# A change to a kernel

A Trainium2 kernel in raw Bass. Each change is traced through the code before it is run; then its result is given, and at the end why.

## The inputs

From the reference program:

~~~python
D_MODEL = 1024
BATCH = 1
SEQ = 256
DEPTH = 1
DEC_BATCH = 8
DEC_SEQ = 8
PAST_LEN = 1024
PAGE_SIZE = 128
SWA_HEADS = 8
SWA_KV_HEADS = 2
SWA_HEAD_DIM = 64
SWA_GROUP = SWA_HEADS // SWA_KV_HEADS
WINDOW = 128
SWA_BLOCK = 128
ATTN_SCALE = SWA_HEAD_DIM ** -0.5
GLA_HEADS = 4
GLA_DK = 64
GLA_DV = 128
GLA_GATE_RANK = 16
GLA_GATE_NORM = 16.0
GLA_CHUNK = 16
GLA_SCALE = GLA_DK ** -0.5
A_WIDTH = SWA_HEADS * SWA_HEAD_DIM
KV_WIDTH = SWA_KV_HEADS * SWA_HEAD_DIM
GLA_K_WIDTH = GLA_HEADS * GLA_DK
B_WIDTH = GLA_HEADS * GLA_DV
IN_SPLITS = (A_WIDTH, KV_WIDTH, KV_WIDTH, GLA_K_WIDTH, GLA_K_WIDTH, B_WIDTH, GLA_GATE_RANK, B_WIDTH, D_MODEL, D_MODEL)
IN_WIDTH = sum(IN_SPLITS)
N_EXPERTS = 32
TOP_K = 4
D_FF = D_MODEL
SWIGLU_ALPHA = 1.702
SWIGLU_LIMIT = 7.0
MOE_BLOCK = 128
NORM_EPS = 1e-5
QK_EPS = 1e-6
NEG_INF = -1e30
kernel_name = "hybrid_swa_sink_gla_moe_step"
_drawn_inputs = setup_inputs
def setup_inputs(seed: int = 0) -> dict:
    key = jax.random.key(seed)
    ks = jax.random.split(key, 32)
    def nrm(k, shape, scale):
        return jax.random.normal(k, shape, jnp.float32) * scale
    win = min(WINDOW, PAST_LEN)
    return {
        "x_prompt": nrm(ks[0], (BATCH, SEQ, D_MODEL), 1.0),
        "x_sample": nrm(ks[1], (DEC_BATCH, DEC_SEQ, D_MODEL), 1.0),
        "cache_swa_k": nrm(ks[2], (DEPTH, DEC_BATCH, win, SWA_KV_HEADS, SWA_HEAD_DIM), 1.0),
        "cache_swa_v": nrm(ks[3], (DEPTH, DEC_BATCH, win, SWA_KV_HEADS, SWA_HEAD_DIM), 1.0),
        "state_gla": nrm(ks[4], (DEPTH, DEC_BATCH, GLA_HEADS, GLA_DK, GLA_DV), 1.0),
        "norm1": 1.0 + nrm(ks[5], (DEPTH, D_MODEL), 0.01),
        "w_in": nrm(ks[6], (DEPTH, D_MODEL, IN_WIDTH), D_MODEL ** -0.5),
        "q_norm": 1.0 + nrm(ks[7], (DEPTH, SWA_HEAD_DIM), 0.01),
        "k_norm": 1.0 + nrm(ks[8], (DEPTH, SWA_HEAD_DIM), 0.01),
        "sinks": nrm(ks[9], (DEPTH, SWA_HEADS), 0.5),
        "w_gk": nrm(ks[10], (DEPTH, GLA_GATE_RANK, GLA_K_WIDTH), GLA_GATE_RANK ** -0.5),
        "b_gk": nrm(ks[11], (DEPTH, GLA_K_WIDTH), 0.01),
        "gla_norm": 1.0 + nrm(ks[12], (DEPTH, GLA_DV), 0.01),
        "w_a": nrm(ks[13], (DEPTH, A_WIDTH, D_MODEL), A_WIDTH ** -0.5),
        "w_b": nrm(ks[14], (DEPTH, B_WIDTH, D_MODEL), B_WIDTH ** -0.5),
        "w_o": nrm(ks[15], (DEPTH, D_MODEL, D_MODEL), D_MODEL ** -0.5),
        "norm2": 1.0 + nrm(ks[16], (DEPTH, D_MODEL), 0.01),
        "w_router": nrm(ks[17], (DEPTH, D_MODEL, N_EXPERTS), D_MODEL ** -0.5),
        "b_router": nrm(ks[18], (DEPTH, N_EXPERTS), 0.01),
        "w1": nrm(ks[19], (DEPTH, N_EXPERTS, D_MODEL, 2 * D_FF), D_MODEL ** -0.5),
        "b1": nrm(ks[20], (DEPTH, N_EXPERTS, 2 * D_FF), 0.01),
        "w2": nrm(ks[21], (DEPTH, N_EXPERTS, D_FF, D_MODEL), D_FF ** -0.5),
        "b2": nrm(ks[22], (DEPTH, N_EXPERTS, D_MODEL), 0.01),
    }
def setup_inputs(seed=0):
    import zlib
    import numpy as np
    out = dict(_drawn_inputs(seed))
    spreads = {}
    factors = {'q_norm': 7.651,
     'k_norm': 5.986,
     'sinks': 35.031,
     'b_gk': 13.007,
     'b1': 8.0,
     'b2': 8.0,
     'gla_norm': 2.897}
    for name, (base, spread) in spreads.items():
        noise = np.random.default_rng([zlib.crc32(name.encode()), seed]).standard_normal(out[name].shape)
        drawn = base * np.exp(spread * noise) if base else spread * noise
        out[name] = __import__('jax').numpy.asarray(drawn.astype(out[name].dtype))
    for name, factor in factors.items():
        out[name] = (out[name] * factor).astype(out[name].dtype)
    return out
~~~

## The kernel

This version passes the check below. Parts that the changes do not touch are left out, as marked.

~~~python
from contextlib import ExitStack
import numpy as np
import concourse.bass as bass
from concourse import mybir
F32 = mybir.dt.float32
I32 = mybir.dt.int32
U32 = mybir.dt.uint32
ALU = mybir.AluOpType
ACT = mybir.ActivationFunctionType
AX = mybir.AxisListType
P = 128
D = 1024
KD = D // P
PROMPT, NSEQ, TSEQ = 256, 8, 8
T = PROMPT + NSEQ * TSEQ
TILES = [(0, 128), (128, 128), (256, 64)]
# ... lines 17 to 19 left out
GH, GDK, GDV, RANK = 4, 64, 128, 16
PAIRS = GH // 2
CHUNK = 32
NCH = PROMPT // CHUNK
CPT = P // CHUNK
EXPERTS, TOPK, FF = 32, 4, 1024
SLOTS = 64
# ... lines 27 to 39 left out
ROOM_ORDER = [0, 12, 16, 4, 8]
ROOMS = len(ROOM_ORDER)
TILE_ORDER = [("k", 0)] + [("va", t) for t in range(3)] + [("q", j) for j in range(4)] \
    + [("qb", j) for j in range(2)] + [("kb", j) for j in range(2)] + [("glow", 0)] \
    + [("vb", t) for t in range(3)] + [("rb", j) for j in range(4)] \
    + [("ga", j) for j in range(8)] + [("gb", j) for j in range(8)]
FIRST_RB = 16
N_USES = ["n1_column", "vectors"] + [f"norm{j}" for j in range(5)] + ["keys"] + [f"attend{s}" for s in range(5)] \
    + [f"gkeys{t}" for t in range(3)] + [f"dv{h}" for h in range(GH)]
XY_USES = ["z"] + [f"scores{s}" for s in range(5)] + ["decays_p", "decays_s"] + [f"state{w}" for w in range(4)]
VW_USES = ["cache"] + [f"probs{s}" for s in range(5)] + ["gla_p", "gla_s"]
def use(uses, name):
    return uses.index(name) + 1
NORMED = [0, 4, 5, 6, 7]
def tiles_done(kind, j):
    return TILE_ORDER.index((kind, j)) + 1
def unit_done(m):
    last = [("va", 2), ("q", 3), ("q", 3), ("qb", 1), ("kb", 1), ("vb", 2), ("vb", 2)]
    return tiles_done(*last[m]) if m < len(last) else FIRST_RB + 2 * (m - 6)
CHUNKS = []
for _p in range(EXPERTS // 2):
    CHUNKS += [("w1", 2 * _p, h) for h in range(2)]
    if _p:
        CHUNKS += [("w2", 2 * _p - 1, 0)]
    CHUNKS += [("w1", 2 * _p + 1, h) for h in range(2)] + [("w2", 2 * _p, 0)]
CHUNKS += [("w2", EXPERTS - 1, 0)]
CHUNK_AT = {c: i for i, c in enumerate(CHUNKS)}
def halved(i):
    return i <= 3 * ROOMS or i >= len(CHUNKS) - 9
LANDED = {}
for _i in range(len(CHUNKS)):
    for _h in range(2 if halved(_i) else 1):
        LANDED[_i, _h] = 1 + max((n for (j, h), n in LANDED.items() if j % ROOMS == _i % ROOMS and h == _h), default=0)
# ... lines 73 to 79 stand in the diff
NCONST = _at
def constants():
    c = {n: np.zeros((P, w), np.float32) for n, (_, w) in CONST_AT.items()}
    p = np.arange(P)
    c["ident"][:] = np.eye(P)
    c["head_mean"][:] = (p[:, None] // HD == p[None] // HD) / HD
    c["dv_mean"][:] = 1.0 / GDV
    c["before"][:] = p[:, None] < p[None]
    c["ones"][:] = 1.0
    key = np.arange(2 * P)[None]
    c["band"][:] = np.where((key > p[:, None]) & (key <= p[:, None] + P), 0.0, NEG)
    seq, tok = p // 32, p % 8
    for half in range(2):
        key = np.arange(P)[None]
        old = key > tok[:, None]
        new = np.arange(NSEQ * TSEQ)[None]
        new = (new // TSEQ == (4 * half + seq)[:, None]) & (new % TSEQ <= tok[:, None])
        c["sample_mask"][:, 192 * half:192 * half + 192] = np.where(np.concatenate([old, new], 1), 0.0, NEG)
    c["gla_mask"][:] = (p[:, None] // CHUNK == p[None] // CHUNK) & (p[:, None] <= p[None])
# ... lines 99 to 105 stand in the diff
    c["slot"][:] = 1 + np.arange(SLOTS)
    c["expert"][:] = np.arange(EXPERTS)
    c["twin"][:] = p[:, None] % 64 == p[None] % 64
    c["before_s"][:64] = s[:, None] < p[None] % 64
    c["fold"][:] = p[:, None] % EXPERTS == np.arange(EXPERTS)[None]
    return np.concatenate([c[n] for n in CONST_AT], 1)
def layer(nc: bass.Bass, x_prompt, x_sample, cache_k, cache_v, state_gla, norm1, w_in, q_norm, k_norm,
          sinks, w_gk, b_gk, gla_norm, w_a, w_b, w_o, norm2, w_router, b_router, w1, b1, w2, b2, consts,
          y_prompt, y_sample, k_prompt, v_prompt, s_prompt, k_sample, v_sample, s_sample):
    with ExitStack() as ctx:
        def sb(name, shape, dt=F32):
            return ctx.enter_context(nc.sbuf_tensor(name, shape, dt))
        def sem(name):
            return ctx.enter_context(nc.semaphore(name))
        ring = sb("ring", [P, RING, 2048])
        cst = sb("cst", [P, NCONST])
        acc = sb("acc", [P, 3, D])
        region2 = sb("region2", [P, 3 * D])
        xnT = sb("xnT", [P, KD, T])
        hnT_flat = sb("hnT", [P, KD * T])
        hnT = hnT_flat[:, :].rearrange("p (k t) -> p k t", k=KD)
        oT = hnT_flat[:, 0:1280].rearrange("p (j t) -> p j t", j=GROUP)
        kT = hnT_flat[:, 1280:1600]
        vA = hnT_flat[:, 1600:1984].rearrange("p (t c) -> p t c", t=3)
        kTok = hnT_flat[:, 1984:2240].rearrange("p (a c) -> p a c", a=2)
        region_kv = ring[:, 12:14, :].rearrange("p a b -> p (a b)")
        region_q = region_kv[:, 0:2304]
        vB = region_kv[:, 2304:3840].rearrange("p (t c) -> p t c", t=3)
        region_g = ring[:, 14:18, :].rearrange("p a b -> p (a b)")
        rbT = region_g[:, 0:1280].rearrange("p (h t) -> p h t", h=GH)
# ... lines 136 to 138 left out
        qbT = ring[:, 18, 0:640].rearrange("p (j t) -> p j t", j=PAIRS)
        kbT = ring[:, 18, 640:1280].rearrange("p (j t) -> p j t", j=PAIRS)
        w_glow = ring[:, 18, 1280:1536].rearrange("p (k c) -> p k c", k=KD)
        wgk = ring[:, 18, 1536:1792]
        b1T = sb("b1T", [P, EXPERTS, 2, KF])
        w_rt = sb("w_rt", [P, KD, EXPERTS])
        b_rt = sb("b_rt", [P, EXPERTS])
        sinkc = sb("sinkc", [P, HEADS])
        sink_s = sb("sink_s", [P, KVH, GROUP])
        sinkr = sb("sinkr", [P, 3, 4])
        cols = sb("cols", [P, 21])
        n2_cols = sb("n2_cols", [P, KD])
        small = sb("small", [P, 64])
        dec = sb("dec", [P, PAIRS, NCH + NSEQ])
        sel = sb("sel", [P, 3, EXPERTS])
        gates = sb("gates", [P, 3, EXPERTS + 2])
        place = sb("place", [P, 3, EXPERTS + 2])
        most = sb("most", [1, 1], I32)
        def const(name, rows_=P):
            a, w = CONST_AT[name]
            return cst[0:rows_, a:a + w]
        ident = const("ident")
        late = ring[:, 4:6, :].rearrange("p a b -> p (a b)")
        ck = late[:, 0:1024].rearrange("p (b c) -> p b c", b=NSEQ)
        cv = late[:, 1024:2048].rearrange("p (b c) -> p b c", b=NSEQ)
        ckT = late[:, 2048:3072].rearrange("p (b c) -> p b c", b=NSEQ)
        S_at = late[:, 3072:4096]
        low = ring[:, 0:4, :].rearrange("p a b -> p (a b)")
        PT_ = PAIRS * T
        zb, lsp, B, D1, D2, q_in, k_in, q_out, k_out = (
            low[:, i * PT_:(i + 1) * PT_].rearrange("p (j t) -> p j t", j=PAIRS) for i in range(9))
        S_all = low[:, 9 * PT_:9 * PT_ + (NCH + 1) * 256].rearrange("p (c j v) -> p c j v", j=PAIRS, v=GDV)
        q_pair = low[:, 3 * PT_:5 * PT_].rearrange("p (a j t) -> p a j t", a=2, j=PAIRS)
        glT = low[:, 3 * PT_:3 * PT_ + T]
# ... lines 173 to 180 stand in the diff
        squares = scratch[:, 640:1280].rearrange("p (b t) -> p b t", b=2)
        rstd_qk = scratch[:, 1280:1920].rearrange("p (b t) -> p b t", b=2)
        S0 = scratch[:, 0:2048].rearrange("p (b j v) -> p b j v", b=NSEQ, j=PAIRS)
        rstd_row = hnT_flat[:, 2240:2240 + T]
        qT = region_q[:, 0:1024].rearrange("p (j t) -> p j t", j=4)
        qS = region_q[:, 1024:1280].rearrange("p (b j t) -> p b j t", b=NSEQ, j=4)
        pT = region_q[:, 1280:2304].rearrange("p (k h q) -> p k h q", k=2, h=4)
        S_new = region_q[:, 0:2048].rearrange("p (b j v) -> p b j v", b=NSEQ, j=PAIRS)
        norm1_row, rows = oT[0:8, 0, 0:P], oT[0:13, 1, 0:P]
        squares_o = xnT[:, 0:4, :]
        rstd_o = xnT[:, 4:8, :]
        moe = hnT_flat
        hn = region2[:, :].rearrange("p (t c) -> p t c", t=3)
        xeT = moe[:, 0:1024].rearrange("p (k s) -> p k s", k=KD)
        u_sb = moe[:, 1024:2048].rearrange("p (q c) -> p q c", q=2)
        xe = moe[:, 1024:2048]
        moe2 = xnT[:, :, :].rearrange("p a b -> p (a b)")
        y_sb = moe2[:, 0:D]
        b2r = [tile[0:EXPERTS, 2, 512:D] for tile in (acc, hn)]
        early = moe2[:, 0:2048]
        hT = moe2[:, 1024:2048].rearrange("p (s f t) -> p s f t", s=2, f=KF)
        glu = moe2[:, 2048:2560].rearrange("p (f t) -> p f t", f=KF)
        lin = moe[:, 2048:2560].rearrange("p (f t) -> p f t", f=KF)
        sig_flat = sb("sig", [P, KF * SLOTS])[:, :]
        sig = sig_flat.rearrange("p (f t) -> p f t", f=KF)
        masks = cst[:, CONST_AT["band"][0]:CONST_AT["slot"][0]]
        pick = masks[:, 0:384].rearrange("p (t s) -> p t s", t=3)
        gpickT = masks[:, 384:384 + T]
        gpick = masks[:, 704:1088].rearrange("p (t s) -> p t s", t=3)
        gateT = masks[0:EXPERTS, 384:384 + T]
# ... lines 211 to 220 left out
        ps = ctx.enter_context(nc.psum_tensor("ps", [P, 8, 512], F32))
        NB, XB, YB, VB_, WB = 3, 4, 5, 6, 7
# ... lines 223 to 234 left out
        n_ready, n_freed = sem("n_ready"), sem("n_freed")
        xy_ready, xy_freed = sem("xy_ready"), sem("xy_freed")
# ... lines 237 to 288 left out
        def _(sp):
            sp.dma_start(acc[:, 0, :], x_tile(0)).then_inc(x_in[0], 16)
            sp.dma_start(cst[:, 0:2 * P], consts[:, 0:2 * P]).then_inc(ident_in, 16)
            for t in (1, 2):
                sp.dma_start(acc[0:TILES[t][1], t, :], x_tile(t)).then_inc(x_in[t], 16)
# ... lines 294 to 318 left out
            sp.wait_ge(xy_freed, use(XY_USES, "state3"))
# ... lines 320 to 422 left out
        def _(pool):
            pool.dma_start(rows[0:8, :], norm2.rearrange("l (k p) -> (l k) p", p=P)).then_inc(rows_in, 16)
            for at, vector in ((10, q_norm), (11, k_norm)):
                pool.dma_start(rows[at:at + 1, :].rearrange("p (g d) -> p g d", g=KVH),
                               vector.unsqueeze(1).broadcast_to([1, KVH, HD])).then_inc(rows_in, 16)
# ... lines 428 to 435 left out
            pool.memset(vB[64:128, 2, :], 0.0).then_inc(pads_ready, 1)
# ... lines 437 to 447 left out
            for dst, src in ((k_sample, cache_k), (v_sample, cache_v)):
                pool.dma_start(dst[0, :, 0:P - TSEQ].rearrange("b w g d -> b w (g d)"),
                               src[0, :, TSEQ:P].rearrange("b w g d -> b w (g d)")).then_inc(stores, 16)
            pool.wait_ge(pj_freed, 8)
            pool.dma_start(v_prompt[0, 0].rearrange("w g d -> w (g d)"), vA[:, 1, :]).then_inc(stores, 16)
            for b in range(NSEQ):
                pool.dma_start(v_sample[0, b, P - TSEQ:P].rearrange("w g d -> w (g d)"),
                               vA[TSEQ * b:TSEQ * b + TSEQ, 2, :]).then_inc(stores, 16)
            pool.wait_ge(n_freed, use(N_USES, "keys"))
            pool.dma_start(k_prompt[0, 0].rearrange("w g d -> w (g d)"), kTok[:, 0, :]).then_inc(stores, 16)
            for b in range(NSEQ):
                pool.dma_start(k_sample[0, b, P - TSEQ:P].rearrange("w g d -> w (g d)"),
                               kTok[TSEQ * b:TSEQ * b + TSEQ, 1, :]).then_inc(stores, 16)
# ... lines 461 to 463 left out
            pool.wait_ge(xy_freed, use(XY_USES, "state3"))
# ... lines 465 to 470 left out
        def _(pe):
# ... lines 472 to 476 left out
            pe.transpose(ps[:, NB, T:T + 8], norm1_row[:, :], ident[0:8, 0:8]).then_inc(n_ready, 1)
            for t, (t0, r) in enumerate(TILES):
                pe.wait_ge(x_in[t], 16)
                for k in (0, 1, 2, 4, 5, 6, 7, 3):
                    if k == 3 and t == 0:
                        pe.wait_ge(n_freed, use(N_USES, "n1_column"))
                    pe.transpose(ps[:, k, t0:t0 + r], acc[0:r, t, P * k:P * k + P], ident[0:r, 0:r])
            for t, (_, r) in enumerate(TILES):
# ... lines 485 to 487 left out
            def vectors_to_columns():
                pe.wait_ge(rows_in, 16 * 5)
                take(N_USES, n_freed, "vectors")
                pe.transpose(ps[:, NB, 0:13], rows[:, :], ident[0:13, 0:13]).then_inc(n_ready, 1)
# ... lines 492 to 496 left out
            def project(n):
# ... lines 498 to 501 left out
                if kind in ("va", "vb"):
                    t0, r = TILES[j]
# ... lines 504 to 549 left out
            def norm_sum(j):
                take(N_USES, n_freed, f"norm{j}")
                pe.wait_ge(sq_ready, j + 1)
                pe.matmul(ps[:, NB, 0:T], const("head_mean"), squares[:, j % 2, :], start=True, stop=True
                          ).then_inc(n_ready, 1)
            def gate_logits():
                take(XY_USES, xy_freed, "z")
                pe.wait_ge(pj_freed, tiles_done("glow", 0))
                for j in range(PAIRS):
                    mm = pe.matmul(ps[:, XB + j, 0:T], wgk[:, P * j:P * j + P], glT[:, :], start=True, stop=True)
                mm.then_inc(xy_ready, 1)
            def cache_keys():
                take(VW_USES, vw_freed, "cache")
                pe.wait_ge(cache_in, 32)
                for b in range(NSEQ):
                    mm = pe.transpose(ps[:, VB_ + b // 4, P * (b % 4):P * (b % 4) + P], ck[:, b, :], ident)
                mm.then_inc(vw_ready, 1)
            def new_keys():
                take(N_USES, n_freed, "keys")
                pe.wait_ge(qk_done, 5)
                pe.transpose(ps[:, NB, 0:P], kT[:, P:2 * P], ident)
                pe.transpose(ps[0:64, NB, P:2 * P], kT[:, PROMPT:T], ident).then_inc(n_ready, 1)
            def scores(s):
                take(XY_USES, xy_freed, f"scores{s}")
# ... lines 574 to 582 left out
                else:
                    pe.wait_ge(vw_freed, 1)
                    for b in range(NSEQ):
# ... lines 586 to 591 left out
                mm.then_inc(xy_ready, 1)
# ... lines 593 to 605 left out
            def attend(s):
                take(N_USES, n_freed, f"attend{s}")
                pe.wait_ge(vw_freed, use(VW_USES, f"probs{s}"))
                outs = [ps[HD * g:HD * g + HD, NB, :] for g in range(KVH)]
# ... lines 610 to 616 left out
                else:
                    for hf in range(2):
                        for g in range(KVH):
                            pe.matmul(outs[g][:, P * hf:P * hf + P], vA[0:64, 2, HD * g:HD * g + HD], pT[0:64, 1, 2 * g + hf, :],
                                      start=True, stop=False, skip_group_check=True)
                        for q in range(4):
                            for g in range(KVH):
                                mm = pe.matmul(outs[g][:, P * hf + 32 * q:P * hf + 32 * q + 32],
                                               cv[:, 4 * hf + q, HD * g:HD * g + HD],
                                               pT[:, 0, 2 * g + hf, 32 * q:32 * q + 32],
                                               start=False, stop=(q == 3), skip_group_check=True)
                mm.then_inc(n_ready, 1)
            def decays(name, tiles):
                take(XY_USES, xy_freed, name)
                pe.wait_ge(gla_ops, 1)
                for t in tiles:
                    t0, r = TILES[t]
                    for j in range(PAIRS):
                        for a in range(2):
                            at = P * (2 * t + j) if t < 2 else 64 * j
                            mm = pe.matmul(ps[0:r, XB + a, at:at + r], k_in[64 * a:64 * a + 64, j, t0:t0 + r],
                                           q_in[64 * a:64 * a + 64, j, t0:t0 + r], start=True, stop=True)
                mm.then_inc(xy_ready, 1)
            def turn_keys(t):
                take(N_USES, n_freed, f"gkeys{t}")
                pe.wait_ge(gla_ops, 1)
                t0, r = TILES[t]
                for j in range(PAIRS):
                    mm = pe.transpose(ps[0:r, NB, P * j:P * j + P], k_out[:, j, t0:t0 + r], ident)
                mm.then_inc(n_ready, 1)
            def state_steps(which):
# ... lines 648 to 662 stand in the diff
                pe.wait_ge(xy_freed, use(XY_USES, "state1"))
                if sample:
                    pe.wait_ge(pads_ready, 6)
                    pe.wait_ge(s0_in, 16)
                for j in range(PAIRS):
                    bank = ps[:, VB_ + j, 0:2 * (T - PROMPT if sample else PROMPT)].rearrange("p (a q) -> p a q", a=2)
                    if sample:
                        for a in range(2):
                            pe.matmul(bank[:, a, :], vB[:, 2, P * (2 * j + a):P * (2 * j + a) + P], AT_s[:, a, j, :],
                                      start=(a == 0), stop=False, skip_group_check=True)
                        for b in range(NSEQ):
                            s0 = TSEQ * b
                            mm = pe.matmul(bank[:, :, s0:s0 + TSEQ], S0[:, b, j, :],
                                           q_pair[:, :, j, PROMPT + s0:PROMPT + s0 + TSEQ],
                                           start=False, stop=(b == NSEQ - 1), skip_group_check=True)
                    else:
                        for a in range(2):
                            for t in range(2):
                                pe.matmul(bank[:, a, P * t:P * t + P], vB[:, t, P * (2 * j + a):P * (2 * j + a) + P],
                                          AT_p[:, a, t, j, :], start=(a == t == 0), stop=False, skip_group_check=True)
                        for c in range(1, NCH):
                            s0 = CHUNK * c
                            mm = pe.matmul(bank[:, :, s0:s0 + CHUNK], S_all[:, c, j, :], q_pair[:, :, j, s0:s0 + CHUNK],
                                           start=False, stop=(c == NCH - 1), skip_group_check=True)
                mm.then_inc(vw_ready, 1)
            def dv_sum(h):
                take(N_USES, n_freed, f"dv{h}")
                pe.wait_ge(sqo_ready, 1)
                pe.matmul(ps[:, NB, 0:T], const("dv_mean"), squares_o[:, h, :], start=True, stop=True
                          ).then_inc(n_ready, 1)
            for n in range(FIRST_RB):
# ... lines 694 to 732 left out
            pe.wait_ge(n_freed, use(N_USES, "attend4"))
# ... lines 734 to 741 left out
            def project_h(t, c, ks, last=False):
                t0, r = TILES[t]
# ... lines 744 to 771 left out
            def logit_parts(t, steps=(0, 1)):
                t0, r = TILES[t]
# ... lines 774 to 788 left out
            def logits(t):
# ... lines 790 to 792 left out
                pe.matmul(ps[:, 0, 0:EXPERTS], lg_parts, const("fold"), start=True, stop=True).then_inc(lg_psum, 1)
            def places(t, parts):
                if t == 2:
                    pe.wait_ge(n_freed, len(N_USES))
                else:
                    pe.wait_ge(placed_freed, ROUTED.index(t))
                for s in parts:
                    pe.wait_ge(sel_ready, ROUTED.index(s) + 1)
                    rr = TILES[s][1]
                    before = const("before_s" if t == 2 else "before")
                    mm = pe.matmul(ps[:, NB, 0:EXPERTS],
                                   (before if s == t else const("ones"))[0:rr, :], sel[0:rr, s, :],
# ... lines 805 to 807 left out
            def twin_sum():
                pe.wait_ge(ss2_ready, 1)
                pe.wait_ge(n_freed, len(N_USES))
                pe.matmul(ps[:, NB, 128:129], const("twin"), small[:, 46:47], start=True, stop=True).then_inc(twin_psum, 1)
# ... lines 812 to 830 left out
            pe.wait_ge(xy_freed, len(XY_USES))
# ... lines 832 to 865 left out
            def count_tokens():
                for t, (_, r) in enumerate(TILES):
                    mm = pe.matmul(ps[0:1, NB, 96:128], const("ones")[0:r, 0:1], sel[0:r, t, :],
                                   start=(t == 0), stop=(t == 2))
                mm.then_inc(pos_psum, 1)
            def turn_dense_gates():
                pe.wait_ge(route_ready, 1)
                pe.wait_ge(lgt_freed, 3)
                for t, (t0, r) in enumerate(TILES):
# ... lines 875 to 896 left out
            def up(n, which, again=None, first=False):
                if not first:
                    pe.wait_ge(u_copied, n)
                for k in range(KD):
                    if first and k == 4:
                        count_tokens()
                    if which == 0 and k % 4 == 0:
                        pe.wait_ge(xe_ready, n + 1 + k // 4)
                    if again is None:
                        i = CHUNK_AT["w1", n, k // 4]
                        slot = ROOM_ORDER[i % ROOMS] + k % 4
# ... lines 908 to 914 left out
                    else:
                        slot = k
                        pe.wait_ge(w1_in[k], 16 * again + 16)
                    weights = early if again is None and n == k == 0 else ring[:, slot, :]
                    columns = weights.rearrange("p (j q x) -> p q j x", q=4, x=4)
                    for q in range(4):
                        o = 64 * (q % 2)
                        mm = pe.matmul(ps[o:o + 64, q // 2, :].rearrange("p (j x) -> p j x", x=4),
                                       xeT[:, k, SLOTS * which:SLOTS * (which + 1)], columns[:, q],
# ... lines 924 to 937 left out
            def down_end(c, part, loads=None):
                main, j = loads is None, 2 * c + part
                slot = ROOM_ORDER[CHUNK_AT["w2", EXPERTS - 1, 0] % ROOMS] + j if main else j
                pe.wait_ge(w2_last[j], 16 if main else 16 * loads + 16)
                for f in range(4 * part, 4 * part + 4):
                    for a in range(2):
                        at = 512 * (f % 4) + 256 * a
                        mm = pe.matmul(ps[64 * a:64 * a + 64, 7 - c, 0:256], hT[:, 1, order_of(f), :],
                                       ring[:, slot, at:at + 256], start=(f == 0), stop=(f == KF - 1), skip_group_check=True)
                mm.then_inc(w2_used, 1)
            def combine_end(p, c):
                for t, (t0, r) in enumerate(TILES):
# ... lines 950 to 952 left out
            def down(n, which, loads=None, first=False, last=False):
# ... lines 954 to 956 left out
                for f in range(KF):
                    if loads is None:
                        i = CHUNK_AT["w2", n, 0]
                        slot = ROOM_ORDER[i % ROOMS] + f // 2
                        if f % 4 == 0 and (i, f // 4) in LANDED:
                            pe.wait_ge(chunk_in[i % ROOMS][f // 4], 16 * LANDED[i, f // 4])
                    elif last:
                        slot = f // 2
                        if f % 2 == 0:
                            pe.wait_ge(w2_last[f // 2], 16 * loads)
                    else:
                        slot = 8 + f // 2
                        if f % 2 == 0:
                            pe.wait_ge(w2_in[f // 2], 16 * loads)
                    for c in range(2):
                        mm = pe.matmul(ps[64 * c:64 * c + 64, 6, :], hT[:, which, order_of(f), :],
                                       ring[:, slot, D * (f % 2) + 512 * c:D * (f % 2) + 512 * c + 512],
# ... lines 974 to 976 left out
            def turn_gates(p):
                pe.wait_ge(gpick_ready, p + 1)
                pe.wait_ge(xe_ready, 2 * p + 2)
                for t, (t0, r) in enumerate(TILES):
# ... lines 981 to 987 left out
            def add_biases(t, bank):
# ... lines 989 to 992 left out
                t0, r = TILES[t]
                spread(bank, t, gateT[:, t0:t0 + r], b2r)
            def combine(c, t, bank):
                if bank == XB:
                    pe.wait_ge(comb_added, c)
                t0, r = TILES[t]
# ... lines 999 to 1080 left out
        def _(act):
# ... lines 1082 to 1089 left out
            def square(t):
                r = TILES[t][1]
# ... lines 1092 to 1094 left out
            def root_x(t):
                r = TILES[t][1]
# ... lines 1097 to 1104 left out
            def evacuate(n):
# ... lines 1106 to 1114 left out
                elif kind in ("va", "vb"):
                    r = TILES[j][1]
                    if kind == "va":
                        nc.scalar.copy(vA[0:r, j, :], ps[0:r, n % 3, 0:P]).then_inc(pj_freed, 1)
                    elif j < 2:
                        nc.scalar.copy(vB[:, j, :], ps[:, n % 3, :]).then_inc(pj_freed, 1)
                    else:
                        nc.scalar.copy(vB[0:64, j, 0:UNIT], ps[0:64, n % 3, 0:UNIT])
                        nc.scalar.copy(vB[0:64, j, UNIT:2 * UNIT], ps[64:128, n % 3, 0:UNIT]).then_inc(pj_freed, 1)
# ... lines 1124 to 1138 left out
            def gla_prep():
                act.wait_ge(xy_freed, use(XY_USES, "z"))
# ... lines 1141 to 1175 left out
            def gla_prompt_out():
                act.wait_ge(vw_ready, use(VW_USES, "gla_p"))
                act.wait_ge(xy_ready, use(XY_USES, "state3"))
                for j in range(PAIRS):
# ... lines 1180 to 1182 left out
            def gla_sample_out():
                act.wait_ge(vw_ready, use(VW_USES, "gla_s"))
                for j in range(PAIRS):
# ... lines 1186 to 1271 left out
            def copy_y(n, which, combined):
                act.wait_ge(w2_used, 4 * n + 4)
                act.wait_ge(comb_done, combined)
                rows_ = slice(SLOTS * which, SLOTS * which + SLOTS)
                nc.scalar.copy(y_sb[rows_, 0:512], ps[0:64, 6, :])
                nc.scalar.copy(y_sb[rows_, 512:D], ps[64:128, 6, :]).then_inc(y_copied, 1)
# ... lines 1278 to 1333 left out
        def _(dve):
# ... lines 1335 to 1339 left out
            def wide(ap, shape):
                return ap.broadcast_to(shape)
            dve.memset(small[:, 62:63], 1.0).then_inc(root_warm, 1)
            dve.wait_ge(n_ready, use(N_USES, "n1_column"))
            dve.tensor_copy(cols[:, 0:8], ps[:, NB, T:T + 8]).then_inc(n_freed, 1)
            def mean_x(t):
                r = TILES[t][1]
                dve.wait_ge(ss_ready, t + 1)
                link(dve.tensor_scalar(small[0:r, 4 + t:5 + t], small[0:r, t:t + 1], 1.0 / D, NORM_EPS, ALU.mult, ALU.add))
                dve.reciprocal(small[0:r, 4 + t:5 + t], small[0:r, 4 + t:5 + t]).then_inc(inv_ms_ready, 1)
            def take_row(t):
                t0, r = TILES[t]
# ... lines 1352 to 1357 left out
            dve.wait_ge(n_freed, use(N_USES, "n1_column"))
            dve.wait_ge(row_copied, 3)
            for k in range(KD):
                dve.scalar_tensor_tensor(xnT[:, k, :], ps[:, k, 0:T], cols[:, k:k + 1], rstd_row, ALU.mult, ALU.mult
                                         ).then_inc(xnT_ready, 1)
            dve.wait_ge(n_ready, use(N_USES, "vectors"))
            dve.tensor_copy(cols[:, 8:21], ps[:, NB, 0:13]).then_inc(n_freed, 1)
            dve.wait_ge(n_freed, use(N_USES, "vectors"))
            for j in range(5):
# ... lines 1367 to 1370 left out
                dve.tensor_scalar(rstd_qk[:, b, :], ps[:, NB, 0:T], QK_EPS, None, ALU.add).then_inc(n_freed, 1)
                dve.wait_ge(n_freed, use(N_USES, f"norm{j}"))
# ... lines 1373 to 1375 left out
                if j:
                    dve.scalar_tensor_tensor(qT[:, j - 1, :], raw[:, b, 0:PROMPT], cols[:, 18:19], rstd_qk[:, b, 0:PROMPT],
                                             ALU.mult, ALU.mult)
                    dve.scalar_tensor_tensor(qS[:, :, j - 1, :], raw[:, b, PROMPT:T].rearrange("p (b t) -> p b t", t=TSEQ),
                                             cols[:, 18:19], rstd_qk[:, b, PROMPT:T].rearrange("p (b t) -> p b t", t=TSEQ),
                                             ALU.mult, ALU.mult).then_inc(qk_done, 1)
                else:
                    dve.scalar_tensor_tensor(kT[:, :], raw[:, b, :], cols[:, 19:20], rstd_qk[:, b, :],
                                             ALU.mult, ALU.mult).then_inc(qk_done, 1)
# ... lines 1385 to 1389 left out
            link(dve.tensor_tensor(sink_s[:, :, :], sinkc[:, :].rearrange("p (g h) -> p g h", g=KVH),
                                   wide(const("head_of").unsqueeze(1), [P, KVH, GROUP]), ALU.mult))
            link(dve.tensor_reduce(small[:, 36:38], sink_s[:, :, :], AX.X, ALU.add))
            link(dve.tensor_copy(sinkr[:, 2, :].rearrange("p (g h) -> p g h", g=KVH),
                                 wide(small[:, 36:38].unsqueeze(2), [P, KVH, 2])))
            dve.wait_ge(xy_ready, use(XY_USES, "z"))
            for j in range(PAIRS):
                last = dve.tensor_scalar(zb[:, j, :], ps[:, XB + j, 0:T], cols[:, 16 + j:17 + j], None, ALU.add)
            last.then_inc(xy_freed, 1)
            dve.wait_ge(xy_freed, use(XY_USES, "z"))
            dve.wait_ge(lsp_ready, 1)
            link(dve.scalar_tensor_tensor(zb, zb, 0.0, lsp, ALU.min, ALU.subtract))
            for j in range(PAIRS):
                scan = dve.tensor_tensor_scan(B[:, j, :], const("keep"), zb[:, j, :], 0.0, ALU.mult, ALU.add)
            link(scan)
            for first, end, c in ((0, PROMPT, CHUNK), (PROMPT, T, TSEQ)):
                b4 = B[:, :, first:end].rearrange("p j (n c) -> p j n c", c=c)
                shape = [P, PAIRS, (end - first) // c, c]
                for dst, at in ((D1, c // 2 - 1), (D2, c - 1)):
                    last = dve.tensor_tensor(dst[:, :, first:end].rearrange("p j (n c) -> p j n c", c=c), b4,
                                             wide(b4[:, :, :, at:at + 1], shape), ALU.subtract)
            last.then_inc(decay_ready, 1)
            dve.wait_ge(n_ready, use(N_USES, "keys"))
            dve.tensor_copy(kTok[:, 0, :], ps[:, NB, 0:P])
            dve.tensor_copy(kTok[0:64, 1, :], ps[0:64, NB, P:2 * P]).then_inc(n_freed, 1)
            def softmax_max(s):
                dve.wait_ge(xy_ready, use(XY_USES, f"scores{s}"))
                if s:
                    dve.wait_ge(vw_ready, use(VW_USES, f"probs{s - 1}"))
                for g in range(KVH):
                    bank = ps[:, XB + g, :]
                    if s < 4:
                        w = 256 if s >= 2 else P
                        out = S_at[:, 512 * g:512 * g + 512].rearrange("p (h c) -> p h c", h=2)[:, :, 256 - w:256]
                        last = dve.scalar_tensor_tensor(
                            out, bank.rearrange("p (h c) -> p h c", h=2)[:, :, 0:w], SCALE,
                            wide(const("band")[:, 256 - w:256].unsqueeze(1), [P, 2, w]), ALU.mult, ALU.add)
                    else:
                        last = dve.scalar_tensor_tensor(S_at[:, 384 * g:384 * g + 384], bank[:, 0:384], SCALE,
                                                        const("sample_mask"), ALU.mult, ALU.add)
                last.then_inc(xy_freed, 1)
                dve.wait_ge(xy_freed, use(XY_USES, f"scores{s}"))
# ... lines 1432 to 1435 left out
                dve.tensor_scalar(small[:, 16:20], small[:, 12:16], -1.0, None, ALU.mult)
# ... lines 1437 to 1441 left out
            def softmax_norm(s):
                dve.wait_ge(exp_done, s + 1)
                all_s = probs_of(s)
                w = (P, P, 256, 256, 192)[s]
                link(dve.tensor_tensor(small[:, 20:24], small[:, 20:24], small[:, 24:28], ALU.add))
                link(dve.reciprocal(small[:, 32:36], small[:, 20:24]))
                dve.tensor_tensor(all_s, all_s, wide(small[:, 32:36].unsqueeze(2), [P, 4, w]), ALU.mult
                                  ).then_inc(p_ready, 1)
            def attended(s):
                dve.wait_ge(n_ready, use(N_USES, f"attend{s}"))
                if s < 4:
                    n, i = divmod(s, 2)
                    dve.tensor_copy(oT[:, 2 * i:2 * i + 2, P * n:P * n + P],
                                    ps[:, NB, 0:256].rearrange("p (j q) -> p j q", j=2)).then_inc(n_freed, 1)
                else:
                    dve.tensor_copy(oT[:, :, PROMPT:T].rearrange("p j (b t) -> p b j t", t=TSEQ),
                                    ps[:, NB, 0:256].rearrange("p (b j t) -> p b j t", b=NSEQ, j=4)).then_inc(n_freed, 1)
            def mask_decays_prompt():
                dve.wait_ge(xy_ready, use(XY_USES, "decays_p"))
                for a in range(2):
                    last = dve.tensor_tensor(AT_p[:, a, :, :, :].rearrange("p t j s -> p (t j) s"),
                                             ps[:, XB + a, :].rearrange("p (c s) -> p c s", c=4),
                                             wide(const("gla_mask").unsqueeze(1), [P, 4, P]), ALU.mult)
                last.then_inc(xy_freed, 1)
            def mask_decays_sample():
                dve.memset(AT_s[64:128, :, :, :], 0.0)
                dve.wait_ge(xy_ready, use(XY_USES, "decays_s"))
                for a in range(2):
                    last = dve.tensor_tensor(AT_s[0:64, a, :, :],
                                             ps[0:64, XB + a, 0:P].rearrange("p (c s) -> p c s", c=2),
                                             wide(const("gla_smask", 64).unsqueeze(1), [64, 2, 64]), ALU.mult)
# ... lines 1473 to 1484 stand in the diff
                    dve.wait_ge(s0_in, 16)
                for c in range(4):
                    for j in range(PAIRS):
                        update = ps[:, XB + c // 2, 256 * (c % 2) + P * j:256 * (c % 2) + P * j + P]
                        if which < 2:
                            n = 4 * which + c
                            if n == 0:
                                last = dve.tensor_copy(S_all[:, 1, j, :], update)
                            else:
# ... lines 1494 to 1500 stand in the diff
                        link(last)
                last.then_inc(xy_freed, 1)
                if which == 0:
                    dve.wait_ge(xy_freed, use(XY_USES, "state0"))
            def gla_operands():
                dve.wait_ge(exps_ready, 1)
                dve.tensor_copy(dec[:, :, 0:NCH], q_out[:, :, CHUNK - 1:PROMPT:CHUNK])
                link(dve.tensor_copy(dec[:, :, NCH:], q_out[:, :, PROMPT + TSEQ - 1:T:TSEQ]))
                dve.tensor_tensor(q_in, q_in, qbT[:, :, :], ALU.mult)
                dve.tensor_tensor(k_in, k_in, kbT[:, :, :], ALU.mult)
                for a in range(2):
                    r0, o0 = 64 * a, 64 * (1 - a)
                    dve.memset(q_pair[o0:o0 + 64, a, :, :], 0.0)
                    dve.tensor_tensor(q_pair[r0:r0 + 64, a, :, :], q_out[r0:r0 + 64, :, :], qbT[r0:r0 + 64, :, :], ALU.mult)
                dve.tensor_tensor(k_out, k_out, kbT[:, :, :], ALU.mult).then_inc(gla_ops, 1)
            softmax_max(0)
            for s in range(4):
                softmax_norm(s)
                softmax_max(s + 1)
                if s == 0:
                    gla_operands()
                attended(s)
            softmax_norm(4)
            mask_decays_prompt()
            attended(4)
            mask_decays_sample()
            mask_keys(0)
            step_states(0)
            mask_keys(1)
            step_states(1)
# ... lines 1531 to 1534 left out
            link(dve.tensor_tensor(rbT[:, :, :], rbT[:, :, :], rsT[:, :, :], ALU.mult))
            dve.wait_ge(pj_freed, tiles_done("gb", 7))
            def merge_a(m):
                dve.wait_ge(mg_ready, m + 1)
                dve.tensor_tensor(gaT[:, m, :], gaT[:, m, :], ps[:, m % 3, 0:T], ALU.mult).then_inc(mg_freed, 1)
            dve.wait_ge(sqo_ready, 1)
            link(dve.scalar_tensor_tensor(obT, obT, cols[:, 20:21], rbT[:, :, :], ALU.mult, ALU.mult))
            def scale_out(h):
                dve.wait_ge(rstdo_ready, h + 1)
                dve.tensor_tensor(obT[:, h, :], obT[:, h, :], rstd_o[:, h, :], ALU.mult).then_inc(ob_done, 1)
            merge_a(0)
            for h in range(GH):
                merge_a(h + 1)
                dve.wait_ge(n_ready, use(N_USES, f"dv{h}"))
                dve.tensor_scalar(rstd_o[:, h, :], ps[:, NB, 0:T], NORM_EPS, None, ALU.add).then_inc(n_freed, 1)
                dve.wait_ge(n_freed, use(N_USES, f"dv{h}"))
# ... lines 1551 to 1557 left out
            for m in range(KD):
                u = KD + m
                dve.wait_ge(mg_ready, u + 1)
                dve.tensor_tensor(gbT[:, m, :], gbT[:, m, :], ps[:, u % 3, 0:T], ALU.mult).then_inc(mg_freed, 1)
# ... lines 1562 to 1569 left out
            def turned_h(t):
                t0 = TILES[t][0]
# ... lines 1572 to 1580 left out
            def rms_h(t):
                if t == 2:
                    dve.wait_ge(twin_psum, 1)
                    total = ps[:, NB, 128:129]
# ... lines 1585 to 1589 left out
                link(dve.tensor_scalar(small[:, 48 + t:49 + t], total, 1.0 / D, NORM_EPS, ALU.mult, ALU.add))
                dve.reciprocal(small[:, 48 + t:49 + t], small[:, 48 + t:49 + t]).then_inc(base2_ready, 1)
            def choose(t):
# ... lines 1593 to 1595 left out
                dve.scalar_tensor_tensor(lg[t], ps[:, 0, 0:EXPERTS], small[:, 52 + t:53 + t], b_rt[:, :],
                                         ALU.mult, ALU.add).then_inc(lgt_freed, 1)
# ... lines 1598 to 1601 left out
                link(dve.tensor_tensor(onehot[t], wide(const("expert").unsqueeze(1), [P, TOPK, EXPERTS]),
                                       wide(idxf[t].unsqueeze(2), [P, TOPK, EXPERTS]), ALU.is_equal))
                dve.tensor_reduce(sel[:, t, :], onehot[t].rearrange("p k e -> p e k"), AX.X, ALU.add
                                  ).then_inc(sel_ready, 1)
                dve.tensor_scalar(top_neg[t], top8[t][:, 0:1], -1.0, None, ALU.mult).then_inc(top_ready, 1)
            def placed(t):
# ... lines 1608 to 1610 left out
                dve.scalar_tensor_tensor(place[:, t, 0:EXPERTS], ps[:, NB, 0:EXPERTS], 1.0, sel[:, t, :],
                                         ALU.add, ALU.mult).then_inc(placed_freed, 1)
                dve.wait_ge(placed_freed, nth)
                dve.tensor_tensor(pick[:, t, :].rearrange("p (e s) -> p e s", e=2), slots_of(2),
                                  wide(place[:, t, 0:2].unsqueeze(2), [P, 2, SLOTS]), ALU.is_equal).then_inc(pick_ready, 1)
            def slots_of(n):
                return wide(const("slot").unsqueeze(1), [P, n, SLOTS])
            def weigh():
# ... lines 1619 to 1621 left out
                link(dve.tensor_tensor(top_e3, top_e3, wide(small[:, 6:9].unsqueeze(2), [P, 3, TOPK]), ALU.mult))
                onehot_g3 = rt[:, 144:528].rearrange("p (a e) -> p a e", e=EXPERTS)
                link(dve.tensor_tensor(onehot_g3, sig_flat[:, 0:384].rearrange("p (a e) -> p a e", e=EXPERTS),
                                       wide(rt[:, 132:144].unsqueeze(2), [P, 3 * TOPK, EXPERTS]), ALU.mult))
# ... lines 1626 to 1639 left out
            dve.tensor_tensor(w_rt[:, :, :], w_rt[:, :, :], wide(cols[:, 8:16].unsqueeze(2), [P, KD, EXPERTS]), ALU.mult
# ... lines 1641 to 1658 left out
            def count():
                dve.wait_ge(pos_psum, 4)
                link(dve.tensor_reduce(small[0:1, 60:61], ps[0:1, NB, 96:128], AX.X, ALU.max))
                dve.tensor_copy(most[:, :], small[0:1, 60:61]).then_inc(count_ready, 1)
            def pick_tokens(p, e):
                dve.wait_ge(gather_done, 2 * p)
                for t in range(3):
                    last = dve.tensor_tensor(pick[:, t, :].rearrange("p (e s) -> p e s", e=2), slots_of(2),
                                             wide(place[:, t, bass.ds(e, 2)].unsqueeze(2), [P, 2, SLOTS]), ALU.is_equal)
                last.then_inc(pick_ready, 1)
            def pick_gates(p, e, fresh=False):
                if not fresh:
                    dve.wait_ge(gpT_done, p)
                for which in range(2):
                    for t, (_, r) in enumerate(TILES):
                        last = dve.tensor_scalar(gpick[0:r, t, SLOTS * which:SLOTS * (which + 1)],
                                                 const("slot", r),
                                                 place[0:r, t, bass.ds(e + which, 1)],
                                                 gates[0:r, t, bass.ds(e + which, 1)], ALU.is_equal, ALU.mult)
                last.then_inc(gpick_ready, 1)
            def take_tokens(p, fresh=False):
# ... lines 1680 to 1683 left out
                for half in range(2):
                    dve.wait_ge(xt_done, 2 * p + half + 1)
                    bank = XB if half else 7
                    dve.tensor_tensor(xeT[:, 4 * half:4 * half + 4, :], ps[:, bank, :].rearrange("p (k s) -> p k s", k=4),
                                      wide(n2_cols[:, 4 * half:4 * half + 4].unsqueeze(2), [P, 4, P]), ALU.mult
                                      ).then_inc(xe_ready, 1)
            def swiglu(n, e, which, fresh=False):
# ... lines 1691 to 1693 left out
                dve.tensor_tensor(glu, ps[:, 2, :].rearrange("p (f t) -> p f t", f=KF),
                                  wide(b1T[:, bass.ds(e, 1), 0, :].rearrange("p a f -> p (a f)").unsqueeze(2), [P, KF, SLOTS]),
# ... lines 1696 to 1698 left out
                dve.tensor_tensor(lin, ps[:, 3, :].rearrange("p (f t) -> p f t", f=KF),
                                  wide(b1T[:, bass.ds(e, 1), 1, :].rearrange("p a f -> p (a f)").unsqueeze(2), [P, KF, SLOTS]),
# ... lines 1701 to 1704 left out
                dve.scalar_tensor_tensor(lin, lin, 1.0, glu, ALU.add, ALU.mult).then_inc(prod_ready, 1)
# ... lines 1706 to 1709 left out
                dve.tensor_tensor(hT[:, which, :, :], lin, sig, ALU.mult).then_inc(h_act, 1)
# ... lines 1711 to 1717 left out
            def body(p, i, first=False, main=False, last=False):
# ... lines 1719 to 1721 left out
                if fresh:
                    weigh()
                    count()
# ... lines 1725 to 1753 left out
            with dve.If(busiest > SLOTS):
                with dve.Fori(1, PASSES) as b:
                    dve.tensor_scalar(const("slot"), const("slot"), float(SLOTS), None, ALU.add).then_inc(slots_moved, 1)
# ... lines 1757 to 1768 left out
def kernel(**inputs):
# ... lines 1770 to 1773 left out
    for name in _INS + ["consts"]:
        a = constants() if name == "consts" else np.ascontiguousarray(inputs[name])
# ... lines 1776 to 1782 left out
~~~

## The check

Each version is built for the chip and then run in the instruction-level simulator with its race detector on. The run must end, and the outputs must be finite and agree with the reference within bounds. A version can fail by a data race, a semaphore race, a deadlock, NaN or inf, wrong values, a read of memory that it has not written, or a refusal by the build. The simulator fills memory that was never written with NaN and refuses most reads of bytes that still belong to an earlier tile.

## Change 1, to the kernel above

~~~diff
--- before.py
+++ after.py
@@ -73,7 +73,7 @@
 CONST_AT, _at = {}, 0
 for _name, _w in [("ident", 128), ("head_mean", 128), ("dv_mean", 128), ("before", 128), ("ones", 128),
                   ("band", 256), ("sample_mask", 384), ("gla_mask", 128), ("gla_smask", 64),
-                  ("chunk_of", 4), ("seq_of", 8), ("head_of", 4), ("keep", 320), ("slot", 64),
+                  ("chunk_of", 4), ("seq_of", 4), ("head_of", 4), ("keep", 320), ("slot", 64),
                   ("expert", 32), ("twin", 128), ("before_s", 128), ("fold", 32)]:
     CONST_AT[_name] = (_at, _w)
     _at += _w
@@ -99,7 +99,7 @@
     s = np.arange(64)
     c["gla_smask"][:64] = (s[:, None] // TSEQ == s[None] // TSEQ) & (s[:, None] <= s[None])
     c["chunk_of"][:] = p[:, None] // CHUNK == np.arange(4)[None]
-    c["seq_of"][:] = p[:, None] // TSEQ == np.arange(8)[None]
+    c["seq_of"][:] = p[:, None] % 32 // TSEQ == np.arange(4)[None]
     c["head_of"][:] = p[:, None] % 32 // 8 == np.arange(4)[None]
     t = np.arange(T)
     c["keep"][:] = np.where(t < PROMPT, t % CHUNK != 0, t % TSEQ != 0)
@@ -173,8 +173,8 @@
         AT_p = low[:, 0:1024].rearrange("p (h t j s) -> p h t j s", h=2, t=2, j=PAIRS)
         AT_s = low[:, 1024:1280].rearrange("p (h j s) -> p h j s", h=2, j=PAIRS)
         x_sq = region2[:, :].rearrange("p (t c) -> p t c", t=3)
-        kM = region2[:, 0:1024].rearrange("p (c k) -> p c k", c=CPT)
-        kMs = region2[:, 1024:3072].rearrange("p (c k) -> p c k", c=NSEQ)
+        kB = region2[:, 0:512].rearrange("p (t k) -> p t k", t=2)
+        kMs = region2[:, 512:1536].rearrange("p (c k) -> p c k", c=4)
         obT = region2[:, 1024:1024 + GH * T].rearrange("p (h t) -> p h t", h=GH)
         scratch = acc[:, :, :].rearrange("p t c -> p (t c)")
         raw = scratch[:, 0:640].rearrange("p (b t) -> p b t", b=2)
@@ -648,15 +648,15 @@
                 take(XY_USES, xy_freed, f"state{which}")
                 pe.wait_ge(n_freed, use(N_USES, f"gkeys{min(which, 2)}"))
                 t = min(which, 2)
-                r = TILES[t][1]
-                for c in range(4):
-                    keys = kM[:, c, :] if which < 2 else kMs[0:64, 4 * (which - 2) + c, :]
-                    for j in range(PAIRS):
+                for j in range(PAIRS):
+                    for c in (0, 2, 1, 3):
+                        row = 32 * (c if which < 2 else c // 2)
+                        keys = kB[:, t, :] if which < 2 else kMs[:, 2 * (which - 2) + c % 2, :]
                         for a in range(2):
                             o = 256 * (c % 2) + P * j
                             mm = pe.matmul(ps[64 * a:64 * a + 64, XB + c // 2, o:o + P],
-                                           keys[:, P * j + 64 * a:P * j + 64 * a + 64],
-                                           vB[0:r, t, P * (2 * j + a):P * (2 * j + a) + P], start=True, stop=True)
+                                           keys[row:row + 32, P * j + 64 * a:P * j + 64 * a + 64],
+                                           vB[row:row + 32, t, P * (2 * j + a):P * (2 * j + a) + P], start=True, stop=True)
                 mm.then_inc(xy_ready, 1)
             def gla_out(sample):
                 take(VW_USES, vw_freed, "gla_s" if sample else "gla_p")
@@ -1473,12 +1473,11 @@
                 last.then_inc(xy_freed, 1)
             def mask_keys(t):
                 dve.wait_ge(n_ready, use(N_USES, f"gkeys{t}"))
-                if t == 1:
-                    dve.wait_ge(xy_ready, use(XY_USES, "state0"))
-                r = TILES[t][1]
-                count, dst, which = ((CPT, kM, "chunk_of"), (NSEQ, kMs[0:64, :, :], "seq_of"))[t == 2]
-                dve.tensor_tensor(dst, wide(ps[0:r, NB, 0:256].unsqueeze(1), [r, count, 256]),
-                                  wide(const(which, r).unsqueeze(2), [r, count, 256]), ALU.mult).then_inc(n_freed, 1)
+                if t == 2:
+                    dve.tensor_tensor(kMs[0:64, :, :], wide(ps[0:64, NB, 0:256].unsqueeze(1), [64, 4, 256]),
+                                      wide(const("seq_of", 64).unsqueeze(2), [64, 4, 256]), ALU.mult).then_inc(n_freed, 1)
+                else:
+                    dve.tensor_copy(kB[:, t, :], ps[:, NB, 0:256]).then_inc(n_freed, 1)
             def step_states(which):
                 dve.wait_ge(xy_ready, use(XY_USES, f"state{which}"))
                 if which == 2:
@@ -1494,7 +1493,7 @@
                                 last = dve.scalar_tensor_tensor(S_all[:, n + 1, j, :], S_all[:, n, j, :],
                                                                 dec[:, j, n:n + 1], update, ALU.mult, ALU.add)
                         else:
-                            b = 4 * (which - 2) + c
+                            b = 4 * (c // 2) + 2 * (which - 2) + c % 2
                             last = dve.scalar_tensor_tensor(S_new[:, b, j, :], S0[:, b, j, :],
                                                             dec[:, j, NCH + b:NCH + b + 1], update, ALU.mult, ALU.add)
                     if which < 2 and c < 3:
~~~

### Trace

1. The diff by hunk.
 - `CONST_AT`: `seq_of` goes from 8 to 4 columns, so later constants and `NCONST` move down 4.
 - `constants()`: `seq_of` becomes `p % 32 // TSEQ` against 0..3.
 - Views of `region2`: `kM` (0:1024) becomes `kB` (0:512, two tiles). `kMs` moves from 1024:3072 to 512:1536, with 4 copies.
 - `state_steps`: the j loop is outermost, c runs 0, 2, 1, 3, and contraction is over 32 rows at `row`. Banks are still XB and XB+1.
 - `mask_keys`: tiles 0 and 1 become a plain copy to `kB`, and tile 2 a four-way mask. The wait on `xy_ready` for `state0` goes.
 - `step_states`: `b` is renumbered.

2. Does the smaller constant break an alias? `masks` runs from `band` to `slot`: 256+384+128+64+4+4+4+320 = 1164 columns. Its largest printed view is `gpick`, ending at 1088. The views fit, and the names resolve through `CONST_AT[name]`. The consts DMA beyond `cst[:, 0:2 * P]` is left out.

3. Is the sample mask numbered as the states are? Row p of tile 2 belongs to sequence p // 8 = 4*(p // 32) + (p % 32 // 8).
 - which=2, c=0: rows 0:32, copy 0, so sequence 0; `b` = 0.
 - which=2, c=3: rows 32:64, copy 1, so sequence 5; `b` = 4+0+1 = 5.
 - which=3, c=2: rows 32:64, copy 2, so sequence 6; `b` = 4+2+0 = 6.
 - which=3, c=3: copy 3, sequence 7; `b` = 7.
 The writer's columns `256 * (c % 2) + P * j` and bank `XB + c // 2` equal the reader's `update` slice. The values agree.

4. Prompt values: chunk c of a tile is rows 32c to 32c+31, exactly what `chunk_of` selected. Contracting `kB[row:row+32, t]` with `vB[row:row+32, t]` leaves out only products that used to be zero. For which=1, c=3, rows 96:128 of tile 1 make chunk 7, which `n = 4 * which + c` = 7 consumes. The arithmetic holds.

5. Can `mask_keys(1)` overwrite keys still being read without its old wait? It writes `kB[:, 1, :]`, columns 256:512, while `state0` reads `kB[:, 0, :]`, columns 0:256. The double buffer replaces the wait; besides, `step_states(0)` stands before it on the Vector queue and waits for `state0`. For the opposite direction, PE holds `state1` on `n_freed` at `gkeys1`. PSUM bank NB is handed over through `take(N_USES, ...)` and `n_freed`.

6. `kMs` now overlaps `obT` (1024:2304) in columns 1024:1536. Could an output overwrite the keys early? `gla_prompt_out` waits `xy_ready` at `state3`, whose matmuls are the last readers of `kMs`; its increment sits on the final matmul, and matmuls complete in program order. The store lines of that function are left out, but the wait precedes them. `kB` and `kMs` are disjoint. Rows 64:128 of `kMs` are not written, and reads reach only rows 0:64.

7. Are the new operands legal? Both matmul operands start at the same partition: 0, 32, 64 or 96. Outputs start at 0 or 64 with 64 partitions. The Trainium skill's TensorE page gives row tiles at exactly those starts. The copy to `kB` is one PSUM input to SBUF on Vector, and the masked form has one PSUM and one SBUF input. No refusal shows.

8. Do matmuls of different row tiles share a bank? Run which=0, j=0:
 - c=0: rows 0:32, bank XB, columns 0:128, output quadrants 0-1 (a=0), then 2-3 (a=1).
 - c=2: rows 64:96, bank XB+1.
 - c=1: rows 32:64, bank XB again, columns 256:384, the same quadrants.
 - c=3: rows 96:128, bank XB+1, the same quadrants as c=2.
 No wait stands between any of these. Before the change every prompt matmul contracted all 128 rows, so no two could occupy separate row groups.

9. Does program order on PE close step 8? The skill's TensorE page says matmuls in distinct row groups run concurrently, starting about 4 ns apart, though in order at start and end. Each matmul here streams 128 columns, so c=0, a=0 can still be writing XB when c=1, a=0 starts, with only three matmuls (c=0, a=1 and the two of c=2) between. The PSUM page says different row tiles may not access one bank at the same time, and that two such writes into one bank × quadrant raise a collision; disjoint columns do not help. Alternating banks separates neighbours only. The question stays open against the code: nothing printed orders c=0 before c=1.

10. The same test for which=2 and 3: `row = 32 * (c // 2)` and bank `XB + c // 2`, so row tile 0 always uses XB and row tile 32 always XB+1. This half keeps one row tile per bank, as `decays` does with `64 * a` and `XB + a`. Only `state0` and `state1` break the pattern. From j=0, c=3 to j=1, c=0 the same exposure recurs (row 96, then rows 0, 64, 32).

11. Remaining places. Every matmul has `start=True, stop=True`, so one clearing another's written-bits costs nothing. `xy_ready` is still incremented once per use and `n_freed` once per `mask_keys`, so no semaphore count changes and no cycle appears. Vector reads of XB follow the `xy_ready` wait.

12. Weighing: numbering, buffers and semaphores hold. The one fault found is in `state0`: row tiles 0 and 32 write bank XB, and 64 and 96 write XB+1, in the same quadrants with nothing between them but queue order. It is met at the first state step and should be reported as a PSUM bank conflict. What remains uncertain is whether the check treats in-order matmuls on one engine as overlapping; if not, the version would pass. The forecast is a data race.

Verdict before the run: it fails with a data race (chance of passing: 42 in 100).

### Result

The version failed with a data race.

~~~text
PsumBankConflict: PSUM bank conflict (core 0): PE WRITE(ps) and the earlier PE WRITE(ps) both use PSUM bank 4, partitions 0-31, and nothing orders them: the earlier instruction is PE instruction #485 and engine PE is only synchronized with PE instructions through #476. PSUM collision: two Tensor Engine matmuls from different row tiles (stationary operands at SBUF partitions 0 and 32, tiling mode 32x64) write the same PSUM bank quadrant (partitions 0-63 and 0-63) without ordering. The PE array runs different row tiles of one tiling mode concurrently; on trn2 this is NRT error 1004 (PSUM_COLLISION) at 4 or more fp32 columns per matmul and silently wrong sums at 1-2 columns.
Prior Instruction I-1258 :  PE Matmult wait:S[n_freed]>=14 out=[dt.float32@ps_set+2048:[[4096, 64], [1, 128]]] in=[dt.float32@ring_set+26880:[[40960, 32], [1, 128]], dt.float32@region2_set:[[3072, 32], [1, 64]]] start_tensor_calc=True stop_tensor_calc=True tile_size=(32, 64) tile_position=(0, 0) 
Current Instruction I-1262 :  PE Matmult out=[dt.float32@ps_set+2304:[[4096, 64], [1, 128]]] in=[dt.float32@ring_set+1337600:[[40960, 32], [1, 128]], dt.float32@region2_set+98304:[[3072, 32], [1, 64]]] start_tensor_calc=True stop_tensor_calc=True tile_size=(32, 64) tile_position=(32, 0) 
~~~

## Trying a fix

Steps 8 and 9 found it: bank 4 is XB, the earlier matmul is c=0 at row 0, the current one c=1 at row 32, both on partitions 0-63. The earlier matmul is PE #485, and PE is synchronized only through #476. A completion wait must separate c=0, 2 from c=1, 3.

~~~diff
--- before.py
+++ after.py
@@ -234,4 +234,5 @@
         sq_ready, var_ready, qk_rstd, qk_done = (sem(n) for n in ("sq_ready", "var_ready", "qk_rstd", "qk_done"))
         n_ready, n_freed = sem("n_ready"), sem("n_freed")
+        state_rows = sem("state_rows")
         xy_ready, xy_freed = sem("xy_ready"), sem("xy_freed")
         vw_ready, vw_freed = sem("vw_ready"), sem("vw_freed")
@@ -649,8 +650,11 @@
                 pe.wait_ge(n_freed, use(N_USES, f"gkeys{min(which, 2)}"))
                 t = min(which, 2)
-                for j in range(PAIRS):
-                    for c in (0, 2, 1, 3):
-                        row = 32 * (c if which < 2 else c // 2)
-                        keys = kB[:, t, :] if which < 2 else kMs[:, 2 * (which - 2) + c % 2, :]
+                for c in (0, 2, 1, 3):
+                    row = 32 * (c if which < 2 else c // 2)
+                    keys = kB[:, t, :] if which < 2 else kMs[:, 2 * (which - 2) + c % 2, :]
+                    if which < 2 and c == 1:
+                        mm.then_inc(state_rows, 1)
+                        pe.wait_ge(state_rows, which + 1)
+                    for j in range(PAIRS):
                         for a in range(2):
                             o = 256 * (c % 2) + P * j
~~~

Chunks 0 and 2 run first for both j, one row tile per bank. The increment on their last matmul, waited for by PE, covers all eight before chunks 1 and 3 touch the banks; `xy_freed` separates successive steps. The new count is 1, then 2, with PE as sole user. The sample steps need no wait. Risks are one more semaphore and a fault in left-out stores or aliases that the early stop hid; both seem small. Chance of passing: 88 in 100.

The patched version passed the check.

The run confirms that one completion wait per prompt state step orders the row tiles in each bank; the patched version was not run on a chip. The patch cures the fault and keeps the change's 32-row contractions and unmasked key copy. It gives up the overlap of chunks 1 and 3 with 0 and 2, and one semaphore. Putting the chunk loop outside also removes step 10's recurrence. The samples need no mending.

## Why change 1 failed

The deciding rule is in the Trainium skill's PSUM page: different row tiles of one tiling mode may not write one bank × quadrant at the same time, disjoint columns included. TensorE queue order does not separate them. Before the change every state matmul contracted from row 0, in one row tile. The hazard is real on a chip: for two such writes at once, that page measured error 1004 at 4 or more fp32 columns per matmul, and these matmuls write 128. Neither version was run on one.

The trace in hindsight. The forecast was right. Steps 8 and 9 decided it, and they hold: they name the row tiles 0 and 32 in XB and the three matmuls between. The result settles the doubt in step 12, whether the check treats in-order matmuls on one engine as overlapping: it does, for different row tiles of one tiling mode in one bank × quadrant. Step 2 left the consts DMA, and step 6 the stores of `gla_prompt_out`, to lines left out; neither carried the forecast, and the passing run showed no second fault there. The recurrence from j=0 to j=1 in step 10 follows from the code, but the failing run stopped at the first pair.

To carry over. When a change cuts a matmul's contraction into row slices at partitions 0, 32, 64 and 96, list for each slice the PSUM bank and output quadrants. Two different row tiles of one tiling mode that meet in one bank × quadrant need something beyond queue order between them, even at disjoint columns.
